# A change to a kernel

A Trainium2 kernel in raw Bass. Each change is traced through the code before it is run; then its result is given, and at the end why.

## The inputs

From the reference program:

~~~python
D_MODEL = 1024
BATCH = 1
SEQ = 256
DEPTH = 1
DEC_BATCH = 1
DEC_SEQ = 1024
PAST_LEN = 512
GRID_W = 64
HEAD_DIM = 128
N_HEADS = D_MODEL // HEAD_DIM
N_KV_HEADS = N_HEADS // 4
Q_BLOCK = 128
ROPE_THETA = 10000.0
ATTN_W = N_HEADS * HEAD_DIM
KV_W = N_KV_HEADS * HEAD_DIM
POOL_WINDOWS = (2, 4, 8, 16)
POOL_GROUPS = len(POOL_WINDOWS)
POOL_W = D_MODEL // 2
POOL_GC = POOL_W // POOL_GROUPS
IN_W = ATTN_W + 2 * KV_W + POOL_W + 2 * D_MODEL
N_EXP_GROUPS = 4
EXP_PER_GROUP = 4
N_EXPERTS = N_EXP_GROUPS * EXP_PER_GROUP
TOP_K = 2
D_EXPERT = 256
EPS = 1e-6
kernel_name = "hybrid_diffusion_prefix_gqa_pool_hiermoe_step"
_drawn_inputs = setup_inputs
def setup_inputs(seed: int = 0) -> dict:
    key = jax.random.key(seed)
    ks = jax.random.split(key, 26)
    f32 = jnp.float32
    nrm = lambda k, shape, s: jax.random.normal(k, shape, f32) * s
    return {
        'x_prompt': nrm(ks[0], (BATCH, SEQ, D_MODEL), 1.0),
        'x_sample': nrm(ks[1], (DEC_BATCH, DEC_SEQ, D_MODEL), 1.0),
        'cache_k': nrm(ks[2], (DEC_BATCH, DEPTH, PAST_LEN, N_KV_HEADS, HEAD_DIM), 1.0),
        'cache_v': nrm(ks[3], (DEC_BATCH, DEPTH, PAST_LEN, N_KV_HEADS, HEAD_DIM), 1.0),
        'c': nrm(ks[4], (DEC_BATCH, D_MODEL), 1.0),
        'c_ctx': nrm(ks[5], (D_MODEL,), 1.0),
        'norm1_g': 1.0 + nrm(ks[6], (DEPTH, D_MODEL), 0.02),
        'norm2_g': 1.0 + nrm(ks[7], (DEPTH, D_MODEL), 0.02),
        'w_ada': nrm(ks[8], (DEPTH, D_MODEL, 6 * D_MODEL), 0.5 * D_MODEL ** -0.5),
        'b_ada': nrm(ks[9], (DEPTH, 6 * D_MODEL), 0.02),
        'w_in': nrm(ks[10], (DEPTH, D_MODEL, IN_W), D_MODEL ** -0.5),
        'q_norm_g': 1.0 + nrm(ks[11], (DEPTH, HEAD_DIM), 0.02),
        'k_norm_g': 1.0 + nrm(ks[12], (DEPTH, HEAD_DIM), 0.02),
        'w_pool': nrm(ks[13], (DEPTH, POOL_GROUPS, POOL_GC, POOL_GC), POOL_GC ** -0.5),
        'pool_scale': 1.0 + nrm(ks[14], (DEPTH, POOL_W), 0.02),
        'w_branch_a': nrm(ks[15], (DEPTH, ATTN_W, D_MODEL), ATTN_W ** -0.5),
        'w_branch_b': nrm(ks[16], (DEPTH, POOL_W, D_MODEL), POOL_W ** -0.5),
        'w_out': nrm(ks[17], (DEPTH, D_MODEL, D_MODEL), D_MODEL ** -0.5),
        'w_router_group': nrm(ks[18], (DEPTH, D_MODEL, N_EXP_GROUPS), D_MODEL ** -0.5),
        'w_router_expert': nrm(ks[19], (DEPTH, D_MODEL, N_EXPERTS), D_MODEL ** -0.5),
        'w_exp_gate': nrm(ks[20], (DEPTH, N_EXPERTS, D_MODEL, D_EXPERT), D_MODEL ** -0.5),
        'w_exp_up': nrm(ks[21], (DEPTH, N_EXPERTS, D_MODEL, D_EXPERT), D_MODEL ** -0.5),
        'w_exp_down': nrm(ks[22], (DEPTH, N_EXPERTS, D_EXPERT, D_MODEL), D_EXPERT ** -0.5),
        'final_norm_g': 1.0 + nrm(ks[23], (D_MODEL,), 0.02),
    }
def setup_inputs(seed=0):
    import zlib
    import numpy as np
    out = dict(_drawn_inputs(seed))
    spreads = {}
    factors = {'cache_k': 8.0,
     'cache_v': 8.0,
     'norm1_g': 2.887,
     'norm2_g': 5.567,
     'q_norm_g': 8.0,
     'k_norm_g': 3.092,
     'pool_scale': 8.0,
     'final_norm_g': 2.902}
    for name, (base, spread) in spreads.items():
        noise = np.random.default_rng([zlib.crc32(name.encode()), seed]).standard_normal(out[name].shape)
        drawn = base * np.exp(spread * noise) if base else spread * noise
        out[name] = __import__('jax').numpy.asarray(drawn.astype(out[name].dtype))
    for name, factor in factors.items():
        out[name] = (out[name] * factor).astype(out[name].dtype)
    return out
~~~

## The kernel

This version passes the check below. Parts that the changes do not touch are left out, as marked.

~~~python
from collections import namedtuple
from contextlib import ExitStack
import numpy as np
import concourse.bass as bass
from concourse import mybir
ALU = mybir.AluOpType
ACT = mybir.ActivationFunctionType
AX = mybir.AxisListType
F32 = mybir.dt.float32
F32R = mybir.dt.float32r
I32 = mybir.dt.int32
P = 128
D = 1024
CTX, LAT, PAST = 256, 1024, 512
TOK = CTX + LAT
# ... lines 16 to 18 left out
HEADS, KV, HD = 8, 2, 128
GRP = HEADS // KV
KEYS = TOK + PAST
KEY_TILES = KEYS // P
LAT_KEYS = LAT + PAST
# ... lines 24 to 27 left out
PAIR = 2 * P
# ... lines 29 to 40 left out
Unit = namedtuple("Unit", "u kv tok par keys key0")
class Tally:
    def __init__(self, eng, sem):
        self.eng, self.sem, self.n, self.extra = eng, sem, 0, 0
    def step(self, ins):
        ins.then_inc(self.sem, 1)
        self.n += 1
        self.eng.wait_ge(self.sem, self.extra + self.n)
    def enter(self, i, per):
        self.start, self.per, self.extra = self.n, per, i * per
# ... lines 51 to 53 left out
def build(nc, io, last_block=99):
    with ExitStack() as ctx:
        base = (nc.sbuf_base + 31) // 32 * 32
        def at(name, shape, dt, off):
            return nc.alloc_sbuf_tensor_at(name, shape, dt, offset=base + off)
        early = []
        passed = nc.alloc_semaphore("passed")
        def sem(name):
            early.append(nc.alloc_semaphore(name))
            return early[-1]
        KB = 1024
        RA, RHL, RKV, RW, RS, RC = 0, 40 * KB, 120 * KB, 176 * KB, 200 * KB, 205 * KB
        psum = ctx.enter_context(nc.psum_tensor("psum", [P, 4096], F32))
# ... lines 67 to 71 left out
        ident = small("ident", [P, P])
# ... lines 73 to 85 left out
        rmax = small("rmax", [P, 4])
        nmax = small("nmax", [P, 2, GRP])
        esum = small("esum", [P, 2, GRP])
        gate1 = small("gate1", [P, 4])
        einv = small("einv", [P, 2, GRP])
        short_max_, short_nmax, short_sum, short_inv = (small(n, [P, GRP]) for n in ("short_max", "short_nmax", "short_sum", "short_inv"))
# ... lines 92 to 101 left out
        stage = at("stage", [P, TOK], F32, RS)
# ... lines 103 to 110 left out
        gst = [at(f"gst{j}", [P, TOK], F32, RA + (30 + 5 * j) * KB) for j in range(2)]
        dpool = at("dpool", [P, 4, TOK], F32, RKV)
        qT = at("qT", [P, HEADS, TOK], F32, RA)
# ... lines 114 to 118 left out
        kT_hi = at("kT_hi", [P, KV, KEYS], F32R, RKV)
        kT_lo = at("kT_lo", [P, KV, KEYS], F32R, RKV + 14 * KB)
        vals = at("vals", [P, KEY_TILES, KV * HD], F32, RKV + 28 * KB)
# ... lines 122 to 138 stand in the diff
        XP_PAIRS, GATE_PAIRS, Q_PAIRS = 2, 7, 4
        G0, Q0, K0, V0, L0 = 2, 9, 13, 14, 15
        N_PAIRS = 16
        def pass_wait(pool):
            pool.sem_inc(passed, 1)
        par_sets = (0, 1536)
# ... lines 145 to 158 stand in the diff
                sp.dma_start(cc[:], io["cvec"]).then_inc(s["c_in"], 16)
                for t in range(TILES):
                    sp.dma_start(xt[:, t, :], io["x"][t]).then_inc(x_in[t], 16)
                    if t == 0:
                        sp.dma_start(ident[:], io["ident"]).then_inc(s["consts"], 16)
# ... lines 164 to 185 left out
                for c in range(4):
                    if c:
                        sp.wait_ge(s["xp_used"], c)
                    sp.dma_start(icnt[:], io["icnt"][c:c + 1, :].broadcast_to([P, TOK])).then_inc(s["icnt_in"], 16)
                    if c == 1:
# ... lines 191 to 199 stand in the diff
                    store_gate(i, 0)
                    load_ada(i + 6, 1)
                    store_gate(i, 1)
# ... lines 203 to 213 left out
                with sp.Fori(0, Q_PAIRS) as i:
                    load_w(i + Q0 + 1)
# ... lines 216 to 236 stand in the diff
                def turn_x(t):
                    pe.wait_ge(s["x_scaled"], t + 1)
# ... lines 239 to 275 left out
                def project(n, j, hooks={}):
                    pe.wait_ge(s[f"w_hi{j}"], n + 1)
                    pe.wait_ge(s[f"w_lo{j}"], n + 1)
                    pe.wait_ge(s[f"ps_free{j}"], n)
                    for k in range(KC):
                        mm = project_k(j, k)
                        if k in hooks:
                            hooks[k]()
                    mm.then_inc(s[f"mm{j}"], 1)
# ... lines 285 to 351 left out
                def hooks(n, j):
                    return {2: lambda: sums(n, j), 5: lambda: spread(n, j)}
                with pe.Fori(0, Q_PAIRS) as i:
                    project(i + Q0, 1, hooks=hooks(i, 0))
                    project(i + Q0 + 1, 0, hooks=hooks(i, 1))
                project(K0, 1, hooks=hooks(4, 0))
# ... lines 358 to 404 stand in the diff
                    act.wait_ge(s["xT_ps"], t + 1)
                    nc.scalar.copy(xnT[:, 0:4, t * P:(t + 1) * P],
# ... lines 407 to 409 left out
                nc.scalar.activation(cs[:], cc[:], ACT.Sigmoid).then_inc(s["c_sig"], 1)
# ... lines 411 to 424 left out
                def split(n, j):
                    act.wait_ge(s["w_in0"], 16 * (n + 1))
                    act.wait_ge(s[f"mm{j}"], n)
                    nc.scalar.copy(w_hi[j][:], w_raw[:, :, j * P:(j + 1) * P]).then_inc(s[f"w_hi{j}"], 1)
# ... lines 429 to 433 left out
                for n in range(XP_PAIRS):
                    for j in range(2):
# ... lines 436 to 440 left out
                        for (o, g, w) in XSEG:
                            ins = nc.scalar.copy(xpad[j][:, o:o + w], psum[:, par_sets[j] + g:par_sets[j] + g + w])
# ... lines 443 to 468 left out
                def root(n, j):
                    act.wait_ge(s["ss_mm"], 2 * n + j + 1)
                    act.wait_ge(s["rs_mm"], 2 * n + j)
                    nc.scalar.activation(rt[:], psum[:, par_sets[j] + TOK:par_sets[j] + TOK + TILES], ACT.Sqrt,
                                         bias=eps[:], scale=1.0 / HD).then_inc(s["rt_sq"], 1)
# ... lines 474 to 476 left out
                    nc.scalar.copy(rsb[:, CTX:TOK], psum[:, AUX[0]:AUX[0] + LAT]).then_inc(s["rs_out"], 1)
                act.wait_ge(s["py_st"], 64)
                with act.Fori(0, Q_PAIRS) as i:
                    for j in range(2):
                        square(i, j)
                        split(i + Q0 + 1, j)
                        root(i, j)
                for j in range(2):
# ... lines 485 to 541 stand in the diff
                    pool.wait_ge(s[f"w_hi{j}"], n + 1)
                    nc.gpsimd.tensor_tensor(w_lo[j][:], w_raw[:, :, j * P:(j + 1) * P], w_hi[j][:], ALU.subtract).then_inc(s[f"w_lo{j}"], 1)
                split(0, 0)
# ... lines 545 to 557 left out
                for j in range(2):
                    split(V0, j)
                    pool.wait_ge(s["q_sin"], HEADS + j + 1)
                    nc.gpsimd.tensor_tensor(kraw[j][:, CTX:TOK], kraw[j][:, CTX:TOK], cos[:], ALU.mult).then_inc(s["q_cos"], 1)
                for j in range(2):
                    pool.wait_ge(s["k_hi"], j + 1)
                    nc.gpsimd.tensor_tensor(kT_lo[:, j, 0:TOK], kraw[j][:], kT_hi[:, j, 0:TOK], ALU.subtract).then_inc(s["k_lo"], 1)
                split(L0, 0)
# ... lines 566 to 572 stand in the diff
                    else:
                        pool.wait_ge(s["w_lo1"], N_PAIRS)
                        pool.wait_ge(s["q_fin"], HEADS)
# ... lines 576 to 583 stand in the diff
                def inverse(r, a, t):
                    own.step(nc.vector.reciprocal(r, r))
# ... lines 586 to 623 left out
                def modulate(k):
                    for q, (g, w) in enumerate(STREAMS):
                        v = xnT[:, k, g:g + w]
                        ins = nc.vector.tensor_scalar(v, v, m1[:, k, q:q + 1], mods[:, k, q:q + 1], ALU.mult, ALU.add)
# ... lines 628 to 733 left out
                with dve.Fori(0, Q_PAIRS) as i:
                    own.enter(i, 24)
                    for j in range(2):
                        h = bass.ds(2 * i + j, 1)
                        norm_rope(i, j, qT[:, h, :].rearrange("p o n -> p (o n)"),
                                  lambda a, b: qT[a:b, h, CTX:TOK].rearrange("p o n -> p (o n)"))
                        dve.sem_inc(s["q_fin"], 1)
                    own.leave(Q_PAIRS)
# ... lines 742 to 762 stand in the diff
        nc.all_engine_barrier()
        pool_hi = at("pool_hi", [P, 4, TOK], F32R, RKV)
        pool_lo = at("pool_lo", [P, 4, TOK], F32R, RKV + 20 * KB)
        pool_raw = at("pool_raw", [P, 4, TOK], F32, RKV + 20 * KB)
        KM = KC + 4
        wm_hi = [at(f"wm_hi{j}", [P, KM, P], F32R, RKV + (42 + 12 * j) * KB) for j in range(2)]
        wm_lo = [at(f"wm_lo{j}", [P, KM, P], F32R, RKV + (48 + 12 * j) * KB) for j in range(2)]
        wm_raw = at("wm_raw", [P, KM, PAIR], F32, RW + 12 * KB)
# ... lines 771 to 776 left out
        for n in ("wm_in wm_hi0 wm_hi1 wm_lo0 wm_lo1 at_hi at_lo_d at_lo_p pl_in pl_hi pl_lo ga_in0 ga_in1 gb_in mmA mmB a_out b_out merged "
                  "mg_hi mg_lo_d mg_lo_p wo_in wo_hi0 wo_hi1 wo_lo0 wo_lo1 mmO0 mmO1 ost_r0 ost_r1 o_turn o_add "
                  "x_in dve_c act_c").split():
            s["m_" + n] = sem("b3_" + n)
        H_LO_POOL = (3, 7)
        lo_before = [sum(k not in H_LO_POOL for k in range(n)) for n in range(KC + 1)]
        prob = [at(f"prob{j}", [P, GRP, LAT_KEYS], F32, RHL + 24 * j * KB) for j in range(2)]
        probT = [[at(f"probT{b}_{j}", [P, GRP * P], F32, RHL + (48 + 4 * b + 2 * j) * KB) for j in range(2)] for b in range(3)]
        q_hi = [at(f"q_hi{j}", [P, GRP, P], F32R, RHL + (60 + 4 * j) * KB) for j in range(2)]
        q_lo = [at(f"q_lo{j}", [P, GRP, P], F32R, RHL + (62 + 4 * j) * KB) for j in range(2)]
        SC, TP, PV = 0, 1536, 3072
# ... lines 788 to 811 stand in the diff
                    after(x, g)
                    if g < GRP - 1:
                        head(x, g + 1)
# ... lines 815 to 832 stand in the diff
                        own.enter(i, per)
                    for r in (1, 2):
                        w, x, n = (latent(2 * i + 8 * kv + r + d, kv)._replace(par=(r + d) % 2) for d in (-1, 0, 1))
                        step(w, x, n)
                    if own:
# ... lines 838 to 847 stand in the diff
        with nc.Block() as block:
# ... lines 849 to 854 stand in the diff
                sp.wait_ge(s["a_fill"], 16 * (TILES + 2))
            @block.tensor
            def _(pe):
# ... lines 858 to 866 stand in the diff
                        pe.matmul(o, q_lo[x.par][:, g, :], kT_hi[:, x.kv, k], start=False, stop=True).then_inc(s["a_scored"], 1)
# ... lines 868 to 877 left out
                def block_(x, g):
# ... lines 879 to 888 left out
                            values(x, c - 3)
# ... lines 890 to 921 stand in the diff
                    act.wait_ge(s["a_neg_max"], 4 * x.u + g + 1)
# ... lines 923 to 929 stand in the diff
                        b, m = c % 3, uses(x, g)
                        if b == 1:
                            continue
                        turned_out(act, nc.scalar.copy, x, g, b, m)
                def tail(x):
# ... lines 935 to 955 stand in the diff
                    if not isinstance(x.u, int) or x.u > 1:
                        pool.wait_ge(s["a_scored"], 12 * x.u - 12)
                    q = qT[:, x.kv * GRP:(x.kv + 1) * GRP, bass.ds(x.tok, P)]
                    pass_wait(pool)
                    nc.gpsimd.tensor_copy(q_hi[x.par][:], q).then_inc(s["a_q_hi_r"], 1)
                    pool.wait_ge(s["a_q_hi_r"], x.u + 1)
# ... lines 962 to 994 stand in the diff
                def block_(x, g):
# ... lines 996 to 998 left out
                def after(x, g):
                    dve.wait_ge(s["a_exped"], 4 * x.u + g + 1)
# ... lines 1001 to 1020 stand in the diff
            @block.sync
            def _(sp):
                def load_wm(n):
                    sp.wait_ge(s["m_wm_lo1"], n)
                    sp.dma_start(wm_raw[:], io["w_merge"][bass.ds(n, 1)].rearrange("o p k n -> p (o k) n")).then_inc(s["m_wm_in"], 16)
# ... lines 1026 to 1054 left out
            def _(pe):
# ... lines 1056 to 1235 left out
        either = routed("either", [P, TILES, NE], F32R)
# ... lines 1237 to 1396 left out
                nc.gpsimd.tensor_copy(before_r[:], tabs["before"]).then_inc(s["r_tabs"], 1)
# ... lines 1398 to 1620 left out
                def step(i, r, more=2):
                    if more > 0:
                        gate_up(i, r + 1)
                    turn_hidden(i, r)
                    if more > 1:
                        turn(i + (r + 2) // 4, (r + 2) % 4)
                    down(i, r)
# ... lines 1628 to 1659 left out
                def step(i, r, more=2):
                    hidden_high(i, r)
                    if more > 1:
                        x_high(i + (r + 2) // 4, (r + 2) % 4)
                    if more > 0:
                        sigmoid(i, r + 1)
                    y_out(i, r)
                    if r % 2 and not isinstance(i, int):
                        gu_high(i + 1, r // 2)
                    if r % 2 == 0 and more > 1:
                        dn_high(i + (r + 2) // 4, (r + 2) // 2 % 2)
# ... lines 1671 to 1710 left out
                def step(i, r, more=2):
                    hidden_low(i, r)
                    if more > 1:
                        x_low(i + (r + 2) // 4, (r + 2) % 4)
                    if more > 0:
                        hidden(i, r + 1)
                    y_out(i, r)
                    if r % 2 and not isinstance(i, int):
                        gu_low(i + 1, r // 2)
                    if r == 0:
                        gu_low_rest(i, 1)
                    if r == 2 and not isinstance(i, int):
                        gu_low_rest(i + 1, 0)
                    if r % 2 == 0 and more > 1:
                        dn_low(i + (r + 2) // 4, (r + 2) // 2 % 2)
# ... lines 1726 to 1929 left out
    io = {name: nc.dram_tensor("in_" + name, a.shape, f32, kind="ExternalInput").ap() for name, a in arrays.items()}
    for name, shape in (("y", (TOK, D)), ("out_k", (KV, HD, CTX)), ("out_v", (KV, HD, CTX))):
        io[name] = nc.dram_tensor(name, shape, f32, kind="ExternalOutput").ap()
    for name, shape in (("gates", (2 * KC, P, TOK)), ("poolT", (4, P, TOK)), ("h2d", (TOK, D)), ("y_sum", (TOK + 2 * P, D))):
        io[name] = nc.dram_tensor(name, shape, f32).ap()
# ... lines 1935 to 1938 left out
~~~

## The check

Each version is built for the chip and then run in the instruction-level simulator with its race detector on. The run must end, and the outputs must be finite and agree with the reference within bounds. A version can fail by a data race, a semaphore race, a deadlock, NaN or inf, wrong values, a read of memory that it has not written, or a refusal by the build. The simulator fills memory that was never written with NaN and refuses most reads of bytes that still belong to an earlier tile.

## Change 1, to the kernel above

~~~diff
--- before.py
+++ after.py
@@ -122,17 +122,17 @@
         kraw = [stage, at("kraw1", [P, TOK], F32, RKV + 40 * KB)]
         vraw = [stage, at("vraw1", [P, TOK], F32, RKV + 45 * KB)]
         kc_raw = at("kc_raw", [P, KV, PAST], F32, RKV + 50 * KB)
-        gst_late = [at("gst_late0", [P, TOK], F32, RKV + 50 * KB), stage]
+        gst_late = [at("gst_late0", [P, TOK], F32, RKV + 50 * KB), at("gst_late1", [P, TOK], F32, RKV + 45 * KB)]
         sq_hi = at("sq_hi", [P, GRP, P], F32R, RW)
         sq_lo = at("sq_lo", [P, GRP, P], F32R, RW + 2 * KB)
-        sprob_early = at("sprob_early", [P, GRP, CTX], F32, RW + 4 * KB)
-        sprobT_early = [at(f"sprobT_early{c}", [P, GRP * P], F32, RKV + (45 + 2 * c) * KB) for c in range(2)]
+        sprob = at("sprob", [P, GRP, CTX], F32, RW + 4 * KB)
+        sprobT = [[at(f"sprobT{b}_{c}", [P, GRP * P], F32, (RS if b == 0 else RKV + 45 * KB) + 2 * c * KB) for c in range(2)] for b in range(2)]
         s = {}
         for n in ("eps_r x_ss rs_used consts rope wpool_in icnt_in x_sq x_scaled xT_ps xT_outa xT_outd c_in c_sig c_silu fa_mm fa_rows fa_turn fa_mods ada_mm0 ada_mm1 ada_rows0 ada_rows1 ada_turn mods_r0 mods_r1 ada_in0 ada_in1 "
                   "mods_b h_raw h_hi_r h_lo_r w_in0 w_hi0 w_hi1 w_lo0 w_lo1 mm0 mm1 ps_free0 ps_free1 pad0 xp_in xp_used "
                   "d_done gate_r0 gate_r1 gate_st0 gate_st1 py_ps py_out py_st sq_r0 sq_r1 ss_mm rt_sq rt_r rs_mm rs_out q_raw q_sin q_cos q_fin "
-                  "k_fin k_hi k_lo kout v_raw vout v_ps v_out_a v_out_d ck_in cache_in cache_hi cache_lo dve_c "
-                  "s_q s_scored s_neg_max s_exped s_normed s_turned s_out_a s_out_d s_pv s_pv_out").split():
+                  "k_fin k_hi k_lo kout0 kout1 v_raw vout0 vout1 v_ps v_out_a v_out_d ck_in cache_in cache_hi cache_lo dve_c "
+                  "s_q s_scored s_neg_max s_exped s_normed s_turned s_out_a s_out_d s_pv s_pv_out late_raw").split():
             s[n] = sem("b1_" + n)
         x_in = [sem(f"x_in{t}") for t in range(TILES)]
         ada_first = [sem(f"ada_first{b}") for b in range(8)]
@@ -145,14 +145,13 @@
         AUX = (3072, 3584)
         ROWS_AT = AUX[0]
         SCALE = HD ** -0.5
-        SHORT_EARLY = 2
-        SHORT_PV = 0
+        SHORTS = 4
         FIRST = (0, 4, 1, 5, 2, 6, 3, 7)
         X_BUFS = 4
         def v_chunk(n):
             j, (g, w) = n // 3, GROUPS[n % 3]
             return (vals[:, g // P:(g + w) // P, j * HD:(j + 1) * HD],
-                    psum[:, AUX[n % 2]:AUX[n % 2] + w].rearrange("p (t d) -> p t d", d=P))
+                    psum[:, par_sets[1] + 512 * (n % 3):par_sets[1] + 512 * (n % 3) + w].rearrange("p (t d) -> p t d", d=P))
         with nc.Block() as block:
             @block.sync
             def _(sp):
@@ -191,9 +190,9 @@
                         load_w(2)
                     if c >= 2:
                         load_ada(5, c - 2)
-                def store_gate(i, j, rows=gst):
+                def store_gate(i, j):
                     sp.wait_ge(s[f"gate_r{j}"], i + 1)
-                    sp.dma_start(io["gates"][bass.ds(2 * i + j, 1)].rearrange("o p n -> p (o n)"), rows[j][:]).then_inc(s[f"gate_st{j}"], 16)
+                    sp.dma_start(io["gates"][bass.ds(2 * i + j, 1)].rearrange("o p n -> p (o n)"), gst[j][:]).then_inc(s[f"gate_st{j}"], 16)
                 with sp.Fori(0, GATE_PAIRS - 1) as i:
                     load_w(i + G0 + 1)
                     load_ada(i + 6, 0)
@@ -216,21 +215,21 @@
                 load_w(V0)
                 for j in range(2):
                     sp.wait_ge(s["q_raw"], HEADS + j + 1)
-                    sp.dma_start(io["out_k"][j], kraw[j][:, 0:CTX]).then_inc(s["kout"], 16)
+                    sp.dma_start(io["out_k"][j], kraw[j][:, 0:CTX]).then_inc(s[f"kout{j}"], 16)
                 sp.wait_ge(s["rs_used"], 2 * Q_PAIRS + 2)
                 sp.dma_start(kc_raw[:], io["cache_k"]).then_inc(s["ck_in"], 16)
                 load_w(L0)
+                sp.wait_ge(s["v_raw"], 1)
+                sp.dma_start(io["out_v"][0], vraw[0][:, 0:CTX]).then_inc(s["vout0"], 16)
                 sp.wait_ge(s["k_lo"], 2)
-                sp.wait_ge(s["kout"], 32)
+                sp.wait_ge(s["kout1"], 16)
                 sp.dma_start(vals[:, TILES:KEY_TILES, :], io["cache_v"]).then_inc(s["cache_in"], 16)
+                sp.wait_ge(s["v_raw"], 2)
+                sp.dma_start(io["out_v"][1], vraw[1][:, 0:CTX]).then_inc(s["vout1"], 16)
                 for j in range(2):
-                    sp.wait_ge(s["v_raw"], j + 1)
-                    sp.dma_start(io["out_v"][j], vraw[j][:, 0:CTX]).then_inc(s["vout"], 16)
-                for j in range(2):
-                    store_gate(GATE_PAIRS, j, gst_late)
-                sp.wait_ge(s["vout"], 32)
-                for j in range(2):
-                    sp.wait_ge(s[f"gate_st{j}"], 16 * GATE_PAIRS + 16)
+                    sp.wait_ge(s[f"kout{j}"], 16)
+                    sp.wait_ge(s[f"vout{j}"], 16)
+                    sp.wait_ge(s[f"gate_st{j}"], 16 * GATE_PAIRS)
                 sp.wait_ge(s["cache_in"], 16)
             @block.tensor
             def _(pe):
@@ -358,47 +357,53 @@
                 project(V0, 0, hooks=hooks(4, 1))
                 def turn_v(n):
                     j, (g, w) = n // 3, GROUPS[n % 3]
-                    pe.wait_ge(s["v_raw"], j + 1)
-                    if n == 0:
-                        pe.wait_ge(s["rs_out"], 20)
-                    if n >= 2:
-                        pe.wait_ge(s["v_out_d" if n % 2 else "v_out_a"], n // 2)
+                    pe.wait_ge(s["v_raw"], 2)
+                    if n >= 3:
+                        pe.wait_ge(s["v_out_d" if n % 2 == 0 else "v_out_a"], (n - 1) // 2)
+                    o = par_sets[1] + 512 * (n % 3)
                     for r in range(w // P):
-                        mm = pe.transpose(psum[:, AUX[n % 2] + r * P:AUX[n % 2] + (r + 1) * P],
-                                          vraw[j][:, g + r * P:g + (r + 1) * P], ident[:])
+                        mm = pe.transpose(psum[:, o + r * P:o + (r + 1) * P], vraw[j][:, g + r * P:g + (r + 1) * P], ident[:])
                     mm.then_inc(s["v_ps"], 1)
-                def early_score(z):
+                def short_score(z):
                     pe.wait_ge(s["s_q"], 2 * z + 2)
-                    pe.wait_ge(s["k_lo"], 2)
                     if z:
                         pe.wait_ge(s["s_out_a"], z)
                         pe.wait_ge(s["s_out_d"], z)
                     else:
-                        pe.wait_ge(s["v_out_a"], 3)
-                        pe.wait_ge(s["v_out_d"], 3)
+                        pe.wait_ge(s["k_lo"], 2)
+                        pe.wait_ge(s["rs_out"], 4 * Q_PAIRS + 4)
+                    kv = z // 2
                     for g in range(GRP):
                         o = psum[:, AUX[0] + CTX * g:AUX[0] + CTX * (g + 1)]
-                        pe.matmul(o, sq_hi[:, g, :], kT_hi[:, 0, 0:CTX], start=True, stop=False)
-                        pe.matmul(o, sq_hi[:, g, :], kT_lo[:, 0, 0:CTX], start=False, stop=False)
-                        mm = pe.matmul(o, sq_lo[:, g, :], kT_hi[:, 0, 0:CTX], start=False, stop=True)
+                        pe.matmul(o, sq_hi[:, g, :], kT_hi[:, kv, 0:CTX], start=True, stop=False)
+                        pe.matmul(o, sq_hi[:, g, :], kT_lo[:, kv, 0:CTX], start=False, stop=False)
+                        mm = pe.matmul(o, sq_lo[:, g, :], kT_hi[:, kv, 0:CTX], start=False, stop=True)
                     mm.then_inc(s["s_scored"], 1)
-                def early_turn(z):
+                def short_turn(z):
                     pe.wait_ge(s["s_normed"], z + 1)
                     for c in range(2):
                         for h in range(GRP):
-                            mm = pe.transpose(psum[:, AUX[c] + h * P:AUX[c] + (h + 1) * P], sprob_early[:, h, c * P:(c + 1) * P], ident[:])
+                            mm = pe.transpose(psum[:, AUX[c] + h * P:AUX[c] + (h + 1) * P], sprob[:, h, c * P:(c + 1) * P], ident[:])
                         mm.then_inc(s["s_turned"], 1)
-                def early_value(z):
-                    pe.wait_ge(s["gate_r0"], GATE_PAIRS + 1)
-                    pe.wait_ge(s["s_pv_out"], z)
+                def short_value(z):
+                    if z == 0:
+                        pe.wait_ge(s["late_raw"], 1)
+                        pe.wait_ge(s["v_out_a"], 3)
+                        pe.wait_ge(s["v_out_d"], 3)
+                    if z == 3:
+                        pe.wait_ge(s["s_pv_out"], 1)
+                    o = 512 * (z % 3)
                     for c, copied in enumerate(("s_out_a", "s_out_d")):
                         pe.wait_ge(s[copied], z + 1)
-                        mm = pe.matmul(psum[:, SHORT_PV:SHORT_PV + 512], vals[:, c, 0:HD], sprobT_early[c][:], start=(c == 0), stop=(c == 1))
+                        mm = pe.matmul(psum[:, o:o + 512], vals[:, c, z // 2 * HD:(z // 2 + 1) * HD], sprobT[z % 2][c][:], start=(c == 0), stop=(c == 1))
                     mm.then_inc(s["s_pv"], 1)
-                project(V0, 1, hooks={4: lambda: turn_v(0), 5: lambda: turn_v(1), 6: lambda: turn_v(2)})
-                project(L0, 0, hooks={1: lambda: turn_v(3), 2: lambda: turn_v(4), 3: lambda: turn_v(5), 5: lambda: early_score(0)})
-                project(L0, 1, hooks={0: lambda: early_turn(0), 1: lambda: early_value(0), 2: lambda: early_score(1),
-                                      5: lambda: early_turn(1), 6: lambda: early_value(1)})
+                def both(*fs):
+                    return lambda: [f(a) for f, a in fs]
+                project(V0, 1)
+                project(L0, 0, hooks={0: both((short_score, 0)), 1: both((turn_v, 0), (turn_v, 1)), 2: both((turn_v, 2), (turn_v, 3)),
+                                      3: both((short_turn, 0), (turn_v, 4)), 4: both((turn_v, 5), (short_score, 1)), 7: both((short_turn, 1))})
+                project(L0, 1, hooks={0: both((short_score, 2)), 1: both((short_value, 0)), 2: both((short_value, 1)), 3: both((short_turn, 2)),
+                                      4: both((short_score, 3)), 5: both((short_value, 2)), 7: both((short_turn, 3), (short_value, 3))})
             @block.scalar
             def _(act):
                 def act_out(t):
@@ -485,57 +490,66 @@
                     square(4, j)
                     split(V0, j)
                     root(4, j)
-                for j in range(2):
+                def k_high(j):
                     act.wait_ge(s["k_fin"], j + 1)
                     nc.scalar.copy(kT_hi[:, j, 0:TOK], kraw[j][:]).then_inc(s["k_hi"], 1)
-                act.wait_ge(s["k_lo"], 2)
-                act.wait_ge(s["kout"], 32)
-                act.wait_ge(s["ss_mm"], 2 * Q_PAIRS + 2)
                 def v_rows(j):
                     act.wait_ge(s[f"mm{j}"], V0 + 1)
+                    act.wait_ge(s["k_lo"], j + 1)
+                    act.wait_ge(s[f"kout{j}"], 16)
+                    act.wait_ge(s["ss_mm"], 2 * Q_PAIRS + 1 + j)
                     nc.scalar.copy(vraw[j][:], psum[:, par_sets[j]:par_sets[j] + TOK]).then_inc(s["v_raw"], 1)
                     act.wait_ge(s["v_raw"], j + 1)
                     act.sem_inc(s[f"ps_free{j}"], 1)
                 def v_out(n):
                     act.wait_ge(s["v_ps"], n + 1)
                     nc.scalar.copy(*v_chunk(n)).then_inc(s["v_out_a"], 1)
-                def late_gate(j):
-                    act.wait_ge(s[f"mm{j}"], L0 + 1)
-                    nc.scalar.activation(gst_late[j][:], psum[:, par_sets[j]:par_sets[j] + TOK], ACT.Sigmoid).then_inc(s[f"gate_r{j}"], 1)
-                def early_exp(z):
+                def short_exp(z):
                     act.wait_ge(s["s_neg_max"], z + 1)
                     act.wait_ge(s["s_turned"], 2 * z)
                     for g in range(GRP):
-                        nc.scalar.activation(sprob_early[:, g, :], psum[:, AUX[0] + CTX * g:AUX[0] + CTX * (g + 1)], ACT.Exp,
+                        nc.scalar.activation(sprob[:, g, :], psum[:, AUX[0] + CTX * g:AUX[0] + CTX * (g + 1)], ACT.Exp,
                                              bias=short_nmax[:, g:g + 1], scale=SCALE, accum_out=short_sum[:, g:g + 1]).then_inc(s["s_exped"], 1)
-                def early_turned(z):
+                def short_turned(z):
                     act.wait_ge(s["s_turned"], 2 * z + 1)
-                    act.wait_ge(s["s_pv"], z)
-                    nc.scalar.copy(sprobT_early[0][:], psum[:, AUX[0]:AUX[0] + 512]).then_inc(s["s_out_a"], 1)
-                def early_values(z):
+                    if z < 2:
+                        act.wait_ge(s["v_ps"], 3 * z + 3)
+                        act.wait_ge(s[f"vout{z}"], 16)
+                    else:
+                        act.wait_ge(s["s_pv"], z - 1)
+                    nc.scalar.copy(sprobT[z % 2][0][:], psum[:, AUX[0]:AUX[0] + 512]).then_inc(s["s_out_a"], 1)
+                def short_values(z):
                     act.wait_ge(s["s_pv"], z + 1)
-                    nc.scalar.copy(qT[:, 0:GRP, z * P:(z + 1) * P],
-                                   psum[:, SHORT_PV:SHORT_PV + 512].rearrange("p (h n) -> p h n", n=P)).then_inc(s["s_pv_out"], 1)
+                    nc.scalar.copy(qT[:, z // 2 * GRP:(z // 2 + 1) * GRP, z % 2 * P:(z % 2 + 1) * P],
+                                   psum[:, 512 * (z % 3):512 * (z % 3) + 512].rearrange("p (h n) -> p h n", n=P)).then_inc(s["s_pv_out"], 1)
+                k_high(0)
                 v_rows(0)
                 split(L0, 0)
+                k_high(1)
                 act.wait_ge(s["ck_in"], 16)
                 nc.scalar.copy(kT_hi[:, :, TOK:KEYS], kc_raw[:]).then_inc(s["cache_hi"], 1)
+                v_rows(1)
+                split(L0, 1)
+                act.wait_ge(s["q_fin"], HEADS)
+                act.wait_ge(s["k_fin"], 2)
                 v_out(0)
                 v_out(2)
-                v_rows(1)
-                split(L0, 1)
+                short_exp(0)
                 v_out(4)
-                early_exp(0)
+                short_turned(0)
+                short_exp(1)
+                act.wait_ge(s["mm0"], L0 + 1)
                 act.wait_ge(s["cache_lo"], 1)
-                late_gate(0)
-                act.wait_ge(s["v_ps"], 6)
-                act.wait_ge(s["vout"], 32)
-                early_turned(0)
-                early_values(0)
-                early_exp(1)
-                early_turned(1)
-                early_values(1)
-                late_gate(1)
+                nc.scalar.copy(gst_late[0][:], psum[:, par_sets[0]:par_sets[0] + TOK]).then_inc(s["late_raw"], 1)
+                short_turned(1)
+                short_exp(2)
+                short_values(0)
+                short_values(1)
+                short_turned(2)
+                short_exp(3)
+                short_values(2)
+                short_turned(3)
+                short_values(3)
             @block.gpsimd
             def _(pool):
                 def split(n, j):
@@ -566,7 +580,7 @@
                 pool.wait_ge(s["cache_hi"], 1)
                 nc.gpsimd.tensor_tensor(kT_lo[:, :, TOK:KEYS], kc_raw[:], kT_hi[:, :, TOK:KEYS], ALU.subtract).then_inc(s["cache_lo"], 1)
                 split(L0, 1)
-                def early_split(z):
+                def short_split(z):
                     q = qT[:, z // 2 * GRP:(z // 2 + 1) * GRP, z % 2 * P:(z % 2 + 1) * P]
                     if z:
                         pool.wait_ge(s["s_scored"], z)
@@ -576,8 +590,8 @@
                     nc.gpsimd.tensor_copy(sq_hi[:], q).then_inc(s["s_q"], 1)
                     pool.wait_ge(s["s_q"], 2 * z + 1)
                     nc.gpsimd.tensor_tensor(sq_lo[:], q, sq_hi[:], ALU.subtract).then_inc(s["s_q"], 1)
-                for z in range(SHORT_EARLY + 1):
-                    early_split(z)
+                for z in range(SHORTS):
+                    short_split(z)
             @block.vector
             def _(dve):
                 own = Tally(dve, s["dve_c"])
@@ -742,21 +756,38 @@
                 for j in range(2):
                     norm_rope(4, j, kraw[j][:], lambda a, b: kraw[j][a:b, CTX:TOK])
                     dve.sem_inc(s["k_fin"], 1)
-                for n in range(1, 6, 2):
-                    dve.wait_ge(s["v_ps"], n + 1)
-                    nc.vector.tensor_copy(*v_chunk(n)).then_inc(s["v_out_d"], 1)
-                dve.wait_ge(s["vout"], 32)
-                for z in range(SHORT_EARLY):
+                def short_low(z):
                     dve.wait_ge(s["s_scored"], z + 1)
                     dve.wait_ge(s["s_exped"], GRP * z)
                     own.step(nc.vector.reduce_max(short_max_[:], psum[:, AUX[0]:AUX[0] + GRP * CTX].rearrange("p (g k) -> p g k", k=CTX), AX.X))
                     nc.vector.tensor_scalar(short_nmax[:], short_max_[:], -SCALE, None, ALU.mult).then_inc(s["s_neg_max"], 1)
+                def short_norm(z):
                     dve.wait_ge(s["s_exped"], GRP * (z + 1))
                     own.step(nc.vector.reciprocal(short_inv[:], short_sum[:]))
-                    nc.vector.tensor_tensor(sprob_early[:], sprob_early[:], short_inv[:].unsqueeze(2).broadcast_to([P, GRP, CTX]), ALU.mult).then_inc(s["s_normed"], 1)
+                    nc.vector.tensor_tensor(sprob[:], sprob[:], short_inv[:].unsqueeze(2).broadcast_to([P, GRP, CTX]), ALU.mult).then_inc(s["s_normed"], 1)
+                def short_turned(z):
                     dve.wait_ge(s["s_turned"], 2 * z + 2)
-                    dve.wait_ge(s["s_pv"], z)
-                    nc.vector.tensor_copy(sprobT_early[1][:], psum[:, AUX[1]:AUX[1] + 512]).then_inc(s["s_out_d"], 1)
+                    if z < 2:
+                        dve.wait_ge(s["v_ps"], 3 * z + 3)
+                        dve.wait_ge(s[f"vout{z}"], 16)
+                    else:
+                        dve.wait_ge(s["s_pv"], z - 1)
+                    nc.vector.tensor_copy(sprobT[z % 2][1][:], psum[:, AUX[1]:AUX[1] + 512]).then_inc(s["s_out_d"], 1)
+                def v_out(n):
+                    dve.wait_ge(s["v_ps"], n + 1)
+                    nc.vector.tensor_copy(*v_chunk(n)).then_inc(s["v_out_d"], 1)
+                dve.wait_ge(s["q_fin"], HEADS)
+                dve.wait_ge(s["k_lo"], 2)
+                short_low(0)
+                v_out(1)
+                v_out(3)
+                short_norm(0)
+                v_out(5)
+                short_turned(0)
+                for z in range(1, SHORTS):
+                    short_low(z)
+                    short_norm(z)
+                    short_turned(z)
         if last_block == 1:
             return dict(vals=vals, qT=qT, kT_hi=kT_hi, kT_lo=kT_lo, mods=mods)
         nc.clear_and_free_semaphores(early)
@@ -788,24 +819,19 @@
         for n in ("q_hi_r q_lo_r scored neg_max exped normed turned0 turned1 turned2 t_out0 t_out1 t_out2 "
                   "pv0 pv1 pv2 pv_unit pv_out dve_c fill zero").split():
             s["a_" + n] = sem("b2_" + n)
-        for n in "q_hi q_lo scored neg_max exped normed turned out_a out_d pv pv_out".split():
-            s["c_" + n] = sem("b2_short_" + n)
+        for n in "gate0 gate1 st".split():
+            s["c_" + n] = sem("b2_late_" + n)
         def latent(u, kv):
             qt = u - 8 * kv
             return Unit(u, kv, (qt + CTX_TILES) * P, None, LAT_KEYS, CTX)
         units = [latent(u, u // 8)._replace(par=u % 2) for u in range(16)]
-        short = [Unit(z, z // 2, z % 2 * P, 0, CTX, 0) for z in range(SHORT_EARLY, 4)]
-        SHORTS = len(short)
-        sprob = at("sprob", [P, GRP, CTX], F32, RW + 4 * KB)
-        sprobT = [at(f"sprobT{c}", [P, GRP * P], F32, RW + (8 + 2 * c) * KB) for c in range(2)]
         def uses(x, g):
             return 4 * x.u + g
         def banks_scored(x, g):
             return 12 * x.u + 3 * g
         def chunks(x, g):
             return range(3 * g, 3 * g + 3)
-        def over_units(eng, head, block_, after, tail, own=None, per=0, short_score=lambda z: None, short_norm=lambda z: None,
-                       short_turn=lambda z: None, short_value=lambda z: None):
+        def over_units(eng, head, block_, after, tail, own=None, per=0, merge_weights=lambda: None):
             def step(w, x, n):
                 for g in range(GRP):
                     block_(w, g)
@@ -815,18 +841,12 @@
                 if n is not None:
                     head(n, 0)
                 tail(w)
-            for g in range(GRP + 1):
-                head(units[g // GRP], g % GRP)
-                if 0 < g <= SHORTS:
-                    short_turn(g - 1)
-                if g < SHORTS:
-                    short_score(g)
-                if g < GRP:
-                    after(units[0], g)
-                if 0 < g <= SHORTS:
-                    short_value(g - 1)
-                if g < SHORTS:
-                    short_norm(g)
+            head(units[0], 0)
+            for g in range(GRP):
+                if g < GRP - 1:
+                    head(units[0], g + 1)
+                after(units[0], g)
+            head(units[1], 0)
             for kv in range(KV):
                 with eng.Fori(0, 3) as i:
                     if own:
@@ -838,10 +858,13 @@
                         own.leave(3)
                 for u in ((7, 8) if kv == 0 else (15,)):
                     step(units[u - 1], units[u], units[u + 1] if u < 15 else None)
+                if kv == 0:
+                    merge_weights()
             for g in range(GRP):
                 block_(units[15], g)
             tail(units[15])
-        SS, TC, SV = 1536, (2560, 3072), 3584
+        def scores_at(x, g):
+            return SC + 1536 * (isinstance(x.u, int) and x.u == 0 and g % 2)
         def turned_out(eng, copy, x, g, b, m):
             eng.wait_ge(s[f"a_turned{b}"], m + 1)
             copy(probT[b][g % 2][:], psum[:, TP + 512 * b:TP + 512 * b + 512]).then_inc(s[f"a_t_out{b}"], 1)
@@ -849,6 +872,10 @@
             @block.sync
             def _(sp):
                 sp.dma_start(wm_raw[:], io["w_merge"][0]).then_inc(s["m_wm_in"], 16)
+                for j in range(2):
+                    sp.wait_ge(s[f"c_gate{j}"], 1)
+                    sp.dma_start(io["gates"][2 * GATE_PAIRS + j], gst_late[j][:]).then_inc(s["c_st"], 16)
+                sp.wait_ge(s["c_st"], 32)
                 sp.wait_ge(s["a_zero"], 1)
                 for t in range(TILES + 2):
                     sp.dma_start(io["y_sum"][t * P:(t + 1) * P, :], stage[:, 0:D]).then_inc(s["a_fill"], 16)
@@ -858,9 +885,14 @@
                 def head(x, g):
                     if g == 0:
                         pe.wait_ge(s["a_q_lo_r"], x.u + 1)
-                    pe.wait_ge(s["a_exped"], 4 * x.u + g)
+                    if not isinstance(x.u, int) or x.u:
+                        pe.wait_ge(s["a_exped"], 4 * x.u + g)
+                    elif g >= 2:
+                        pe.wait_ge(s["a_exped"], g - 1)
+                    elif g == 1:
+                        pe.wait_ge(s["c_gate1"], 1)
                     for b in range(3):
-                        o = psum[:, SC + 512 * b:SC + 512 * (b + 1)]
+                        o = psum[:, scores_at(x, g) + 512 * b:scores_at(x, g) + 512 * (b + 1)]
                         k = slice(x.key0 + 512 * b, x.key0 + 512 * (b + 1))
                         pe.matmul(o, q_hi[x.par][:, g, :], kT_hi[:, x.kv, k], start=True, stop=False)
                         pe.matmul(o, q_hi[x.par][:, g, :], kT_lo[:, x.kv, k], start=False, stop=False)
@@ -890,32 +922,7 @@
                 def tail(x):
                     for c in range(x.keys // P)[-3:]:
                         values(x, c)
-                def short_score(z):
-                    x = short[z]
-                    pe.wait_ge(s["c_q_lo"], z)
-                    pe.wait_ge(s["c_exped"], GRP * z)
-                    for g in range(GRP):
-                        o = psum[:, SS + CTX * g:SS + CTX * (g + 1)]
-                        pe.matmul(o, sq_hi[:, g, :], kT_hi[:, x.kv, 0:CTX], start=True, stop=False)
-                        pe.matmul(o, sq_hi[:, g, :], kT_lo[:, x.kv, 0:CTX], start=False, stop=False)
-                        mm = pe.matmul(o, sq_lo[:, g, :], kT_hi[:, x.kv, 0:CTX], start=False, stop=True)
-                    mm.then_inc(s["c_scored"], 1)
-                def short_turn(z):
-                    pe.wait_ge(s["c_normed"], z + 1)
-                    pe.wait_ge(s["c_out_a"], z)
-                    pe.wait_ge(s["c_out_d"], z)
-                    for c in range(2):
-                        for h in range(GRP):
-                            mm = pe.transpose(psum[:, TC[c] + h * P:TC[c] + (h + 1) * P], sprob[:, h, c * P:(c + 1) * P], ident[:])
-                        mm.then_inc(s["c_turned"], 1)
-                def short_value(z):
-                    x = short[z]
-                    pe.wait_ge(s["c_pv_out"], z)
-                    for c, copied in enumerate(("c_out_a", "c_out_d")):
-                        pe.wait_ge(s[copied], z + 1)
-                        mm = pe.matmul(psum[:, SV:SV + 512], vals[:, c, x.kv * HD:(x.kv + 1) * HD], sprobT[c][:], start=(c == 0), stop=(c == 1))
-                    mm.then_inc(s["c_pv"], 1)
-                over_units(pe, head, block_, lambda x, g: None, tail, short_score=short_score, short_turn=short_turn, short_value=short_value)
+                over_units(pe, head, block_, lambda x, g: None, tail)
             @block.scalar
             def _(act):
                 def head(x, g):
@@ -923,7 +930,7 @@
                     if g == 0 and (not isinstance(x.u, int) or x.u > 1):
                         for b in range(3):
                             act.wait_ge(s[f"a_turned{b}"], 4 * x.u - 4)
-                    nc.scalar.activation(prob[x.par][:, g, 0:x.keys], psum[:, SC:SC + x.keys], ACT.Exp, bias=nmax[:, x.par, g:g + 1],
+                    nc.scalar.activation(prob[x.par][:, g, 0:x.keys], psum[:, scores_at(x, g):scores_at(x, g) + x.keys], ACT.Exp, bias=nmax[:, x.par, g:g + 1],
                                          scale=SCALE, accum_out=esum[:, x.par, g:g + 1]).then_inc(s["a_exped"], 1)
                 def block_(x, g):
                     for c in chunks(x, g):
@@ -935,21 +942,13 @@
                     act.wait_ge(s["a_pv_unit"], x.u + 1)
                     nc.scalar.copy(qT[:, x.kv * GRP:(x.kv + 1) * GRP, bass.ds(x.tok, P)],
                                    psum[:, PV + 512 * x.par:PV + 512 * x.par + 512].rearrange("p (h n) -> p h n", n=P)).then_inc(s["a_pv_out"], 1)
-                def short_score(z):
-                    act.wait_ge(s["c_neg_max"], z + 1)
-                    act.wait_ge(s["c_turned"], 2 * z)
-                    for g in range(GRP):
-                        nc.scalar.activation(sprob[:, g, :], psum[:, SS + CTX * g:SS + CTX * (g + 1)], ACT.Exp, bias=short_nmax[:, g:g + 1],
-                                             scale=SCALE, accum_out=short_sum[:, g:g + 1]).then_inc(s["c_exped"], 1)
-                def short_turn(z):
-                    act.wait_ge(s["c_turned"], 2 * z + 1)
-                    nc.scalar.copy(sprobT[0][:], psum[:, TC[0]:TC[0] + 512]).then_inc(s["c_out_a"], 1)
-                def short_value(z):
-                    x = short[z]
-                    act.wait_ge(s["c_pv"], z + 1)
-                    nc.scalar.copy(qT[:, x.kv * GRP:(x.kv + 1) * GRP, x.tok:x.tok + P],
-                                   psum[:, SV:SV + 512].rearrange("p (h n) -> p h n", n=P)).then_inc(s["c_pv_out"], 1)
-                over_units(act, head, block_, lambda x, g: None, tail, short_score=short_score, short_turn=short_turn, short_value=short_value)
+                def merge_weights():
+                    act.wait_ge(s["m_wm_in"], 16)
+                    nc.scalar.copy(wm_hi[0][:], wm_raw[:, :, 0:P]).then_inc(s["m_wm_hi0"], 1)
+                nc.scalar.copy(q_hi[0][:], qT[:, 0:GRP, CTX:CTX + P]).then_inc(s["a_q_hi_r"], 1)
+                nc.scalar.activation(gst_late[1][:], psum[:, par_sets[1]:par_sets[1] + TOK], ACT.Sigmoid).then_inc(s["c_gate1"], 1)
+                nc.scalar.activation(gst_late[0][:], gst_late[0][:], ACT.Sigmoid).then_inc(s["c_gate0"], 1)
+                over_units(act, head, block_, lambda x, g: None, tail, merge_weights=merge_weights)
             @block.gpsimd
             def _(pool):
                 def split(x):
@@ -962,33 +961,18 @@
                     pass_wait(pool)
                     nc.gpsimd.tensor_tensor(q_lo[x.par][:], q, q_hi[x.par][:], ALU.subtract).then_inc(s["a_q_lo_r"], 1)
                 def head(x, g):
-                    if g == 0:
+                    if g == 0 and (not isinstance(x.u, int) or x.u):
                         split(x)
-                def short_score(z):
-                    if z == 0:
-                        return
-                    x = short[z]
-                    pool.wait_ge(s["c_scored"], z)
-                    q = qT[:, x.kv * GRP:(x.kv + 1) * GRP, x.tok:x.tok + P]
-                    nc.gpsimd.tensor_copy(sq_hi[:], q).then_inc(s["c_q_hi"], 1)
-                    pool.wait_ge(s["c_q_hi"], z)
-                    nc.gpsimd.tensor_tensor(sq_lo[:], q, sq_hi[:], ALU.subtract).then_inc(s["c_q_lo"], 1)
-                def short_value(z):
-                    if z == len(short) - 1:
-                        pool.wait_ge(s["m_wm_in"], 16)
-                        nc.gpsimd.tensor_copy(wm_hi[0][:], wm_raw[:, :, 0:P]).then_inc(s["m_wm_hi0"], 1)
-                        pool.wait_ge(s["m_wm_hi0"], 1)
-                        nc.gpsimd.tensor_tensor(wm_lo[0][:], wm_raw[:, :, 0:P], wm_hi[0][:], ALU.subtract).then_inc(s["m_wm_lo0"], 1)
-                    if z == 0:
-                        nc.gpsimd.memset(stage[:, 0:D], 0.0).then_inc(s["a_zero"], 1)
-                over_units(pool, head, lambda x, g: None, lambda x, g: None, lambda x: None, short_score=short_score, short_value=short_value)
+                def merge_weights():
+                    nc.gpsimd.memset(stage[:, 0:D], 0.0).then_inc(s["a_zero"], 1)
+                over_units(pool, head, lambda x, g: None, lambda x, g: None, lambda x: None, merge_weights=merge_weights)
             @block.vector
             def _(dve):
                 own = Tally(dve, s["a_dve_c"])
                 def head(x, g):
                     for b in range(3):
                         dve.wait_ge(s["a_scored"], banks_scored(x, g) + b + 1)
-                        ins = nc.vector.reduce_max(rmax[:, b:b + 1], psum[:, SC + 512 * b:SC + 512 * (b + 1)], AX.X)
+                        ins = nc.vector.reduce_max(rmax[:, b:b + 1], psum[:, scores_at(x, g) + 512 * b:scores_at(x, g) + 512 * (b + 1)], AX.X)
                     own.step(ins)
                     own.step(nc.vector.reduce_max(rmax[:, 3:4], rmax[:, 0:3], AX.X))
                     nc.vector.tensor_scalar(nmax[:, x.par, g:g + 1], rmax[:, 3:4], -SCALE, None, ALU.mult).then_inc(s["a_neg_max"], 1)
@@ -1001,20 +985,12 @@
                     own.step(nc.vector.reciprocal(einv[:, x.par, g:g + 1], esum[:, x.par, g:g + 1]))
                     v = prob[x.par][:, g, 0:x.keys]
                     nc.vector.tensor_scalar(v, v, einv[:, x.par, g:g + 1], None, ALU.mult).then_inc(s["a_normed"], 1)
-                def short_score(z):
-                    dve.wait_ge(s["c_scored"], z + 1)
-                    dve.wait_ge(s["c_neg_max"], z)
-                    own.step(nc.vector.reduce_max(short_max_[:], psum[:, SS:SS + GRP * CTX].rearrange("p (g k) -> p g k", k=CTX), AX.X))
-                    nc.vector.tensor_scalar(short_nmax[:], short_max_[:], -SCALE, None, ALU.mult).then_inc(s["c_neg_max"], 1)
-                def short_norm(z):
-                    dve.wait_ge(s["c_exped"], GRP * (z + 1))
-                    dve.wait_ge(s["c_normed"], z)
-                    own.step(nc.vector.reciprocal(short_inv[:], short_sum[:]))
-                    nc.vector.tensor_tensor(sprob[:], sprob[:], short_inv[:].unsqueeze(2).broadcast_to([P, GRP, CTX]), ALU.mult).then_inc(s["c_normed"], 1)
-                def short_turn(z):
-                    dve.wait_ge(s["c_turned"], 2 * z + 2)
-                    nc.vector.tensor_copy(sprobT[1][:], psum[:, TC[1]:TC[1] + 512]).then_inc(s["c_out_d"], 1)
-                over_units(dve, head, block_, after, lambda x: None, own, 24, short_score, short_norm, short_turn)
+                def merge_weights():
+                    dve.wait_ge(s["m_wm_hi0"], 1)
+                    nc.vector.tensor_tensor(wm_lo[0][:], wm_raw[:, :, 0:P], wm_hi[0][:], ALU.subtract).then_inc(s["m_wm_lo0"], 1)
+                dve.wait_ge(s["a_q_hi_r"], 1)
+                nc.vector.tensor_tensor(q_lo[0][:], qT[:, 0:GRP, CTX:CTX + P], q_hi[0][:], ALU.subtract).then_inc(s["a_q_lo_r"], 1)
+                over_units(dve, head, block_, after, lambda x: None, own, 24, merge_weights=merge_weights)
         if last_block == 2:
             return dict(qT=qT)
         with nc.Block() as block:
~~~

### Trace

1. The hunks in order.
- Allocations: `gst_late[1]` moves from `stage` to RKV+45K (5 KB, 45–50K). `sprob` stays at RW+4K. `sprobT[0]` is at RS+0/2K (inside `stage`), `sprobT[1]` at RKV+45K/47K (inside `vraw1` and `gst_late1`).
- Semaphores: `kout`, `vout` are split per j, and `late_raw` is new.
- `v_chunk` moves from AUX to 1536+512*(n%3), banks 3–5.
- Sync: late gate stores leave block 1, and out_v[0] goes before cache_v.
- PE: four short units are interleaved with L0; values go to banks 0–2.
- ACT, Pool, DVE follow this.
- Block 2: the short streams go; `gate0 gate1 st` are added; unit 0 alternates scores between banks 0–2 and 3–5; the first q split goes to ACT and DVE; `merge_weights` goes to ACT/DVE, and the memset follows kv 0.

2. Projection hooks. `project(n, j)` waits `ps_free{j}` ≥ n, then writes 1280 columns at `par_sets[j]`: j=0 banks 0–2, j=1 banks 3–5. `hooks[k]()` runs after step k. During `project(L0,0)` banks 0–2 are being accumulated and banks 3–5 hold V0's second half until `v_rows(1)` has read it. `turn_v` waits `v_raw` ≥ 2, which is that read. Banks 3–5 are free then.

3. Does `project(L0,1)` overwrite `turn_v` results before they are copied? It waits `ps_free1` ≥ 15, raised by ACT in `v_rows(1)`, before the copies. Its k=0 matmuls write banks 3, 4, 5. Chunks 3, 4, 5 sit there, copied by DVE (3), ACT (4), DVE (5). What orders PE behind those copies? PE order: L0,0 k4: `turn_v(5)`, `short_score(1)`; k7: `short_turn(1)`; then L0,1 k0. `short_score(1)` waits `s_out_a` ≥ 1 and `s_out_d` ≥ 1. DVE's `short_turned(0)` comes after `v_out(5)` in DVE order; ACT's `short_turned(0)` after `v_out(4)`. Both queues are strict FIFO, per the Trainium skill's TensorE page, so the increments of `s_out_*` follow the copies' reads. `short_turn(1)` further needs `s_normed` ≥ 2, later still in DVE's stream. A detector that demands a semaphore chain gets in-order completion on one engine here. The order stands.

4. `turn_v` waits, parity. Copies: ACT n=0,2,4; DVE 1,3,5. Bank reuse: n=3 reuses 0's bank (ACT): waits n%2==1 → `v_out_a` ≥ 1. n=4 reuses 1's (DVE): `v_out_d` ≥ (3)//2=1. n=5 reuses 2's (ACT): `v_out_a` ≥ 2. Right.

5. Can these waits deadlock? PE: `short_score(0)` at k0 of L0,0; needs `s_q` ≥ 2, `k_lo` 2, `rs_out` 20. Pool's `short_split(0)` follows `split(L0,1)`, which waits `w_hi1` ≥ 16. ACT's `split(L0,1)` waits `mm1` ≥ 15, raised by `project(V0,1)`, already issued by PE. Pool's cache_lo wait needs `cache_hi`: ACT copies it after `ck_in`, before `v_rows(1)`. Pool's `split(L0,0)` needs `w_hi0` 16: ACT waits `mm0` ≥ 15. Good. `project(V0,1)` needs `ps_free1` ≥ 14 and weights for V0. No cycle.
ACT: `v_rows(0)` waits `k_lo` ≥ 1, which needs `k_hi` 1 (`k_high(0)` before). `k_high(1)` comes after `split(L0,0)`. Pool: `split(V0,·)`, `k_lo` j=0, `k_lo` j=1, then `split(L0,0)`. Pool j=1 waits `k_hi` 2, reached after ACT's `split(L0,0)`, which waits `w_in0` ≥ 16·16 and `mm0` ≥ 15. Does load L0 depend on Pool? `load_w` is left out; it presumably awaits V0's raw use by Pool `split(V0,1)`, earlier. Sync order: kout waits `q_raw`, `rs_used` 10, then `load_w(L0)`. None need k_high(1).
Sync then waits `v_raw` 1, `k_lo` 2, `kout1`, `v_raw` 2. `v_rows(1)` needs `ck_in`, issued. Fine.

6. ACT continues: `v_out(0)` needs `v_ps` 1: `turn_v(0)` at k1, after `short_score(0)`. `v_out(2)`: `turn_v(2)` has no copy wait. `short_exp(0)` needs `s_neg_max` 1; DVE `short_low(0)` after `s_scored` 1. PE k2: `turn_v(3)` waits `v_out_a` 1. k3: `short_turn(0)` waits `s_normed` 1; DVE does `v_out(1)`, `v_out(3)` (`v_ps` 4), `short_norm(0)` after 4 exps. PE then `turn_v(4)` waits `v_out_d` 1, `turn_v(5)` waits `v_out_a` 2. ACT `v_out(4)` needs `v_ps` 5. `short_turned(0)` needs `s_turned` 1, `v_ps` 3, `vout0`. DVE `v_out(5)` needs `v_ps` 6: k4. But `short_score(1)` comes after `turn_v(5)`. Fine.
ACT `short_exp(1)`: `s_neg_max` 2, `s_turned` 2. Then `mm0` ≥ 16, raised after the k7 hook? `mm.then_inc` follows the loop, attached to the k7 matmul `mm`, but the k7 hook is called before it.

7. With hook 7 present, `hooks[7]()` emits `short_turn(1)` first; the increment is attached to an instruction object already issued, whose slot precedes the transposes. So `mm0` rises at the k7 matmul. If instead it counted later it would still not cycle: `short_turn(1)` waits `s_normed` 2, which needs `short_exp(1)`, before ACT's `mm0` wait. Same at L0,1 k7: `short_turn(3)` and `short_value(3)`; nobody in block 1 waits `mm1` 16.

8. PE L0,1: needs `w_lo1` 16, met. k0 `short_score(2)` needs `s_q` 6 and `s_out` 2. `s_out_a` 2: ACT `short_turned(1)` after the `late_raw` copy, needing `mm0` and `cache_lo`; no dependence on L0,1. It needs `v_ps` 6, `vout1`. `vout1` is issued after cache_v; fine. k1 `short_value(0)`: `late_raw` 1, `v_out_a/d` 3, bank 0. k2 `short_value(1)`: bank 1. k3 `short_turn(2)`: needs `s_normed` 3, from `short_exp(2)`, which follows `short_turned(1)`. k4 `short_score(3)`: `s_out_a` 3. ACT order: `short_values(0)`, `(1)`, `short_turned(2)` (`s_pv` ≥ 1). OK. k5 `short_value(2)` bank 2. k7 `short_turn(3)`, then `short_value(3)` bank 0, waits `s_pv_out` 1. ACT: `short_exp(3)`, `short_values(2)`, `short_turned(3)` waits `s_pv` 2. No cycle.

9. Buffer hazards. AUX: `short_turn(z)` overwrites scores after `s_normed`, after exps. `short_low(z)` reads after `s_scored`. `short_score` after both outs. `sprob`: `short_exp(z)` waits `s_turned` 2z. `short_sum` is rewritten by `short_exp(z)` after `short_norm(z-1)`, through `s_turned`. `short_max_` to tensor_scalar: `own.step` waits. `short_nmax` rewrite waits `s_exped` 4z. sprobT[0] over `stage`: z=0 waits `v_ps` 3 (vraw0 read by chunks 0–2) and `vout0`. z=1 over `vraw1`: `v_ps` 6, `vout1`. z≥2: `s_pv` z-1, the last reader of that buffer. `vraw0` on `stage` = `kraw0`: written after `k_lo` ≥ 1, `kout0`, `ss_mm` 9.  `kraw0`'s k_hi read is on ACT itself: `k_lo` ≥ 1 covers it, since Pool waits `k_hi` ≥ 1 before that. `gst_late0` over `kc_raw`: waits `cache_lo`.

10. cache_v destination `vals[:, 10:14]`: RKV+28K+10K to 42K, over `kraw1` (40–45K). Readers: `k_lo` 2, `kout1`. The squares that `ss_mm` counts? `v_rows(1)` does not write there. PE's `sums` reads squares, not `kraw1`; the passing order waited for `k_lo` 2 and `kout` 32. `out_v` shares no bytes. v_chunk writes `vals` tiles 0–9 at 28–38K: free.

11. qT writes by `short_values(z)` for heads 0–3, columns z*P: Pool's `short_split(z)` read them, proved through `s_q`→`s_scored`→`s_pv`. `sq_hi` at RW against `w_raw`: does `short_split(0)` at RW wait for L0's raw reads? `w_raw` address is left out; two wait lines between are unprinted but kept. `sprob` at RW+4K is written by ACT `short_exp(0)`, after `s_scored` 1, which follows `s_q` 2 on Pool, after `split(L0,1)`. ACT's own split is earlier. Ordered.

12. Block 2. ACT sigmoid reads banks 3–5 (L0,1) in place from block 1; block end and semaphore clearing lie between, and other banks are untouched. PE head(0,0) writes banks 0–2: block-1 `short_values` all finished. head(0,1) writes 3–5 after `c_gate1`. head(0,2) writes 0–2: `a_exped` ≥ 1. head(0,3): `a_exped` ≥ 2. head(1,0): x.u=1, waits 4. ACT exp(0,0) may run with PE in 3–5: different banks. `gst_late1` write 45–50K: sprobT[1] finished. PSUM of TP 1536 by block_(0,0) transposes: overlaps banks 3–5 scores of (0,3), after head(1,0) waited `a_exped` 4. DVE's reduce reads precede exp by `a_neg_max`. Good. In `head`, DVE `rmax` rewrite: own.step covers its readers except the last tensor_scalar; with g+1 immediately following now as `head(0,1)` before `after(0,0)`. `rmax[:,0:3]` is last read by the stepped reduce; `rmax[:,3]` rewritten after a wait on own step that follows tensor_scalar in FIFO. Fine.

13. Tally: DVE per is 24 per Fori trip; block 2 head has 2 steps, after has 1: 3·4·2=24. Prologue now has no short steps, and Tally counts are self-adjusting. `merge_weights` on DVE uses no step.

14. q split: ACT raises `a_q_hi_r` to 1; DVE raises `a_q_lo_r` to 1. Pool unit 1: `a_q_hi_r` ≥ 2. Could Pool's increment for unit 1 arrive before ACT's? Pool `split(units[1])` has no `a_scored` wait (x.u=1), so Pool's copy may raise `a_q_hi_r` to 1 while ACT's copy is unfinished. DVE's `wait_ge(a_q_hi_r, 1)` can then be met by Pool's increment, letting DVE read q_hi[0] unwritten. Is Pool held by something? `over_units` on Pool: `head(units[0],0)` nothing, heads g>0 nothing, `head(units[1],0)` → split: condition `not isinstance(x.u,int) or x.u > 1` is false for 1. `pass_wait` only increments `passed`. No wait precedes `tensor_copy(q_hi[1])`. So Pool and ACT race on the same semaphore from block start.

15. Likewise `a_q_lo_r`: Pool's lo for unit 1 waits `a_q_hi_r` ≥ 2, thus follows ACT's; but DVE's `q_lo[0]` increment and Pool's `q_lo[1]` are unordered, so PE's wait `a_q_lo_r` ≥ 1 can be met by Pool's while `q_lo[0]` is unfinished. Both waits can be met by different increments. Nothing closes it.

16. Remaining: `merge_weights`: ACT waits `m_wm_in`, DVE waits `m_wm_hi0`. `wm_raw` at RW+12K, `wm_hi0` RKV+42–48K overlaps `gst_late1` (45–50K), and `wm_lo0` 48–54K overlaps `gst_late0`. Store reads of them finish before `c_st` 32, on Sync only; ACT's write of `wm_hi0` waits only `m_wm_in` 16, issued earlier than the stores. Nothing orders the gate DMA reads before it, apart from much elapsed time: a second unordered pair. `stage` memset on Pool: sprobT[0] was done in block 1.

17. Weighing: values, banks and deadlock checks close. Two faults remain: the shared `a_q_hi_r`/`a_q_lo_r` increments from two engines (present on every schedule, at block 2's start), and the `wm_hi0`-over-`gst_late1` write much later. The first is met first and is a wait that different increments can meet, so the forecast is a semaphore race, with a data race as the alternative report.

Verdict before the run: it fails with a semaphore race (chance of passing: 8 in 100).

### Result

The version failed with a semaphore race.

~~~text
SemaphoreRace: DVE (I-4785) waits for semaphore $137 b2_q_hi_r >= 1, which can be met by Pool (I-4661) (incremented it to 1) and also by Activation (I-4287) (incremented it to 2): on hardware the wait may pass after either.
~~~

## Trying a fix

Step 14 found it: the message's `DVE` wait for `b2_q_hi_r >= 1` guards `q_lo[0]`; `Activation` raises it for `q_hi[0]`, `Pool` for `q_hi[1]`. Pool must follow unit 0's low half, which also closes step 15; step 16's overlap needs `c_st`.

~~~diff
--- before.py
+++ after.py
@@ -945,4 +945,5 @@
                 def merge_weights():
                     act.wait_ge(s["m_wm_in"], 16)
+                    act.wait_ge(s["c_st"], 32)
                     nc.scalar.copy(wm_hi[0][:], wm_raw[:, :, 0:P]).then_inc(s["m_wm_hi0"], 1)
                 nc.scalar.copy(q_hi[0][:], qT[:, 0:GRP, CTX:CTX + P]).then_inc(s["a_q_hi_r"], 1)
@@ -955,4 +956,6 @@
                     if not isinstance(x.u, int) or x.u > 1:
                         pool.wait_ge(s["a_scored"], 12 * x.u - 12)
+                    else:
+                        pool.wait_ge(s["a_q_lo_r"], 1)
                     q = qT[:, x.kv * GRP:(x.kv + 1) * GRP, bass.ds(x.tok, P)]
                     pass_wait(pool)
~~~

Only unit 1 takes the new `else`. Pool's increments of both semaphores then follow ACT's and DVE's first ones, so each wait for 1 has one source. The `c_st` wait puts both gate reads before `wm_hi[0]` and, through `m_wm_hi0`, before `wm_lo[0]`. Neither wait closes a cycle, since neither unit 0's split nor the stores depend on the waiting instruction. The remaining risk is a hidden fault in left-out lines. Chance of passing: 80 in 100.

The patched version passed the check.

The run confirms that the patched version passes the check; it was not run on a chip. The new `else` cures the reported fault and step 15's twin. It gives up an overlap: Pool's copy to `q_hi[1]` now waits for DVE's `q_lo[0]`. Moving that wait down to Pool's subtraction would leave the reported race, because Pool's copy could again raise `a_q_hi_r` first. A wait for `a_q_hi_r` at 1 before the copy, with the wait for `a_q_lo_r` at 1 before the subtraction, would order both pairs by the rule below, but no run tried it. No run tested or reported the `c_st` hunk alone, so its need rests on the addresses.

## Why change 1 failed

An increment that a wait does not count is safe when it is ordered after the wait, or after the increments that the wait counted. The rule is settled from the tools' source. Before the change Pool made both splits, so the increments of each semaphore came in its own order. A chip could be harmed too: the Trainium skill's overview says engines run in parallel and synchronize only through semaphores, so DVE could subtract stale data.

The trace in hindsight. The forecast was right. Step 14 decided it, and its order of increments is the one reported. Step 15's twin was not run to a report, but the patched version orders it too.

Step 16's second fault, `wm_hi0` at RKV+42K to 48K over `gst_late1` at 45K to 50K while its store may still read, was not run to a report either. The patched version closes it through `act.wait_ge(s["c_st"], 32)`.

Step 11 is false in two details. `short_values(z)` writes heads 0 to 3 only for z = 0 and 1, and heads 4 to 7 for z = 2 and 3, in columns `z % 2 * P`; the order it argues from `s_q` to `s_pv` still holds. The two wait lines of `short_split(0)` that it calls unprinted are printed: `pool.wait_ge(s["w_lo1"], N_PAIRS)` and `pool.wait_ge(s["q_fin"], HEADS)`. Neither detail touches the verdict. Steps 5 and 11 rested on left-out lines for `load_w` and the address of `w_raw`, and step 10 on unprinted squares; the patched version supports them only in the simulator.

To carry over. When a change lets a second engine raise a semaphore, check for each wait on it that every increment the wait does not count is ordered after the wait or after the increments that it counts.
